# A change to a kernel

A Trainium2 kernel in Tile. Each change is traced through the code before it is run; then its result is given, and at the end why.

## The inputs

From the reference program:

~~~python
D_MODEL = 1024
BATCH = 1
SEQ = 256
DEPTH = 2
CHUNK = 64
Q_BLOCK = 128
SSD_HEADS = 8
SSD_HEAD_DIM = 64
SSD_WIDTH = SSD_HEADS * SSD_HEAD_DIM
SSD_GROUPS = 2
SSD_STATE = 128
SSD_CONV = 4
SSD_CHUNK = CHUNK
DIFF_HEADS = 4
DIFF_HEAD_DIM = 64
DIFF_V_DIM = 2 * DIFF_HEAD_DIM
DIFF_WIDTH = DIFF_HEADS * DIFF_V_DIM
ROT_DIM = DIFF_HEAD_DIM // 4
ROPE_THETA = 500000.0
MIX_WIDTH = SSD_WIDTH + DIFF_WIDTH
CONV_CH = SSD_WIDTH + 2 * SSD_GROUPS * SSD_STATE
QK_WIDTH = DIFF_HEADS * 2 * DIFF_HEAD_DIM
IN_SPLITS = (SSD_WIDTH, SSD_WIDTH + CONV_CH, SSD_WIDTH + CONV_CH + SSD_HEADS,
             SSD_WIDTH + CONV_CH + SSD_HEADS + QK_WIDTH,
             SSD_WIDTH + CONV_CH + SSD_HEADS + 2 * QK_WIDTH)
IN_COLS = SSD_WIDTH + CONV_CH + SSD_HEADS + 2 * QK_WIDTH + DIFF_WIDTH
D_FF = 2816
FFN_RES_WEIGHT = 0.5
DEEPNORM_ALPHA = (2 * DEPTH) ** 0.25
DEEPNORM_BETA = (8 * DEPTH) ** -0.25
N_SUB = 3
LN_EPS = 1e-5
~~~

The reference program's inputs, by name, type and shape:

~~~text
x: float32 [1, 256, 1024]
c: float32 [1, 1024]
positions: int32 [1, 256]
w_ada: float32 [2, 1024, 9216]
b_ada: float32 [2, 9216]
w_ffn_in: float32 [2, 2, 1024, 5632]
w_ffn_out: float32 [2, 2, 2816, 1024]
w_in: float32 [2, 1024, 3080]
conv_w: float32 [2, 4, 1024]
conv_b: float32 [2, 1024]
dt_bias: float32 [2, 8]
a_log: float32 [2, 8]
d_skip: float32 [2, 8]
ssd_norm_w: float32 [2, 512]
diff_lambda: float32 [2, 4, 64]
subln_w: float32 [2, 128]
w_out: float32 [2, 1024, 1024]
ln_g: float32 [2, 3, 1024]
ln_b: float32 [2, 3, 1024]
~~~

## The kernel

This version passes the check below. Parts that the changes do not touch are left out, as marked.

~~~python
import math
from contextlib import ExitStack
import numpy as np
import concourse.bass as bass
import concourse.tile as tile
from concourse import mybir
from concourse.masks import make_identity
from concourse._compat import with_exitstack
F32 = mybir.dt.float32
F32R = mybir.dt.float32r
I32 = mybir.dt.int32
AF = mybir.ActivationFunctionType
ALU = mybir.AluOpType
AX = mybir.AxisListType
PSUM = bass.MemoryType.PSUM
P = 128
D = 1024
KT = D // P
SEQ = 256
T = SEQ // P
DEPTH = 2
DFF = 2816
BC = 256
NB = DFF // BC
N_SUB = 3
ALPHA = (2 * DEPTH) ** 0.25
EPS = 1e-5
HEADS = 8
HD = 64
CHUNK = 64
ROPE_THETA = 500000.0
# ... lines 32 to 39 stand in the diff
    ctx: ExitStack,
    tc: tile.TileContext,
    x_in: bass.AP,
    c_in: bass.AP,
    positions: bass.AP,
    w_ada: bass.AP,
    b_ada: bass.AP,
# ... lines 47 to 61 left out
):
    nc = tc.nc
    V, S, G, PE = nc.vector, nc.scalar, nc.gpsimd, nc.tensor
    cp = ctx.enter_context(tc.tile_pool(name="cp", bufs=1))
    wp = ctx.enter_context(tc.tile_pool(name="wp", bufs=NW))
    rp = ctx.enter_context(tc.tile_pool(name="rp", bufs=NRAW))
    hp = ctx.enter_context(tc.tile_pool(name="hp", bufs=NDEF + LAG))
    tp = ctx.enter_context(tc.tile_pool(name="tp", bufs=2))
    sm = ctx.enter_context(tc.tile_pool(name="sm", bufs=3))
    pacc = ctx.enter_context(tc.tile_pool(name="pacc", bufs=2, space=PSUM))
    pgu = ctx.enter_context(tc.tile_pool(name="pgu", bufs=2, space=PSUM))
    pms = ctx.enter_context(tc.tile_pool(name="pms", bufs=2, space=PSUM))
    def wtile(shape, name, dt=F32):
        return wp.tile([P] + list(shape), dt, tag="w", name=name)
    def mps(name):
        return pms.tile([P, 512], F32, tag="ms", name=name)
    def gps(name):
        return pgu.tile([P, 512], F32, tag="gu", name=name)
    def aps(name):
        return pacc.tile([P, D], F32, tag="acc", name=name)
    def f(ap):
        return ap.bitcast(F32)
    def mm3(o, lh, ll, rh, rl, first, last):
        PE.matmul(o, lhsT=lh, rhs=rh, start=first, stop=False)
        PE.matmul(o, lhsT=lh, rhs=rl, start=False, stop=False)
        PE.matmul(o, lhsT=ll, rhs=rh, start=False, stop=last)
    def split(src, hi, lo):
        S.copy(hi, src)
        V.tensor_tensor(lo, src, f(hi), op=ALU.subtract)
    ident = cp.tile([P, P], F32, name="ident")
    make_identity(nc, ident)
    ones = cp.tile([P, P], F32, name="ones")
    G.memset(ones, 1.0)
    tri = cp.tile([P, P], F32, name="tri")
    G.affine_select(out=tri, in_=ones, compare_op=ALU.is_ge, fill=0.0, base=0,
                    pattern=[[1, P]], channel_multiplier=-1)
    gtm = cp.tile([P, P], F32, name="gtm")
    G.affine_select(out=gtm, in_=ones, compare_op=ALU.is_gt, fill=0.0, base=0,
                    pattern=[[-1, P]], channel_multiplier=1)
    neghalf = cp.tile([P, 16], F32, name="neghalf")
    G.memset(neghalf, -0.5)
    xs = cp.tile([P, T, D], F32, name="xs")
    uH = cp.tile([P, T, KT, P], F32R, name="uH")
    uL = cp.tile([P, T, KT, P], F32R, name="uL")
    def rstd(ms, n, name):
        r = sm.tile([P, 16], F32, tag="rs", name=name)
        G.tensor_tensor(r[:, :n], ms, neghalf[:, :n], op=ALU.pow)
        return r
    items = []
    pos = {"load": 0, "hi": 0, "lo": 0}
    raws, tiles, done = {}, {}, {}
    late = []
    def plan(kind, key, src):
        done[kind, key] = 2 * len(items) + 2
        items.append((kind, key, src))
    def issue_loads(upto):
        while pos["load"] < min(upto, len(items)):
            kind, key, src = items[pos["load"]]
            shape = [P, KT, BC] if kind == "cols" else [P, 2, D]
            raw = rp.tile(shape, F32, tag="raw", name=f"raw_{key}")
# ... lines 122 to 127 stand in the diff
        return raws[i][:, 4 * h:4 * h + 4, :] if kind == "cols" else raws[i][:, h, :]
    def hi_step():
# ... lines 130 to 136 stand in the diff
        hi = wtile(shape, f"h{key}_{h}", F32R)
        lo = wtile(shape, f"l{key}_{h}", F32R)
        tiles.setdefault((kind, key), []).append((hi, lo))
        S.copy(hi, raw_half(n))
        pos["hi"] += 1
        return True
    def hi(n):
        for _ in range(n):
            if pos["hi"] >= 2 * len(items) or pos["hi"] >= 2 * pos["load"] or not hi_step():
                return
    def step(n=1):
        for _ in range(n):
            k = pos["lo"]
            if k >= 2 * len(items):
                return
# ... lines 152 to 160 stand in the diff
                ht, lt = tiles[kind, key][h]
                V.tensor_tensor(lt, raw_half(k), f(ht), op=ALU.subtract)
            pos["lo"] += 1
            if h == 1:
                issue_loads(i + 1 + NRAW)
    def upto(kind, key):
        step(done[kind, key] - pos["lo"])
    def take(kind, key):
        upto(kind, key)
        return tiles.pop((kind, key))
    def flush():
        while late:
            late.pop(0)()
    cT = cp.tile([P, KT], F32, name="cT")
    bcol = []
    def setup_cond():
        crow = tp.tile([KT, P], F32, tag="row8", name="crow", bufs=1)
        nc.sync.dma_start(crow, c_in.rearrange("o (k p) -> (o k) p", p=P))
        brs = []
        for l in range(DEPTH):
            br = tp.tile([72, P], F32, tag=f"brow{l}", name=f"br{l}", bufs=1)
            brs.append(br)
            nc.sync.dma_start(br, b_ada[l].rearrange("(r p) -> r p", p=P))
        for t in range(T):
            nc.sync.dma_start(xs[:, t, :], x_in[0, t * P:(t + 1) * P, :])
        issue_loads(NRAW)
        pc = mps("pc")
        PE.transpose(pc[:, :KT], crow, ident[:KT, :KT])
        S.activation(cT, pc[:, :KT], AF.Silu)
        for l in range(DEPTH):
            pb = mps(f"pb{l}")
            PE.transpose(pb[:, :72], brs[l], ident[:72, :72])
            bt = cp.tile([P, 72], F32, name=f"bcol{l}")
# ... lines 194 to 201 stand in the diff
        return [(l, 3 * s + 2, q) for q in range(4)]
    def ada_step(key, raw, k):
        l, ch, q = key
        kt = 2 * q + k
        s, w = divmod(ch, 3)
        if kt == 0:
            adas[l, ch] = wtile([D], f"ada{l}_{ch}")
            if w == 2:
                G.memset(adas[l, ch], 0.0)
                nc.sync.dma_start(adas[l, ch][0:1, :], b_ada[l, ch * D:(ch + 1) * D].unsqueeze(0))
        acc = adas[l, ch]
        if kt == 0 and w < 2:
            V.tensor_scalar(acc, raw, cT[:, 0:1], None, op0=ALU.mult)
        else:
# ... lines 216 to 221 stand in the diff
            gr = wtile([D], f"gate{l}_{s}")
            gates[l, s] = gr
            half = 1.0 if s == 1 else 0.5
            for h in range(2):
                pp = mps(f"pg{l}_{s}_{h}")
# ... lines 227 to 320 stand in the diff
                fn()
        return gap
    H1 = lambda: hi(1)
    H2 = lambda: hi(2)
    ST = lambda: step(1)
    def form_a(o, t, w):
        for kt in range(KT):
            wh, wl = w[kt // 4]
            mm3(o, uH[:, t, kt, :], uL[:, t, kt, :], wh[:, kt % 4, :], wl[:, kt % 4, :], kt == 0, kt == KT - 1)
    def form_b(o, w, j):
        sl = slice(j * P, (j + 1) * P)
        for kt in range(KT):
            wh, wl = w[kt // 4]
            mm3(o, wh[:, kt % 4, sl], wl[:, kt % 4, sl], uH[:, :, kt, :], uL[:, :, kt, :], kt == 0, kt == KT - 1)
    class Ffn:
        def __init__(self, l, s, ada):
# ... lines 337 to 341 left out
            self.ada = list(ada)
        def plan_in(self, b):
            plan("cols", f"g{self.nm}_{b}", self.win[:, b * BC:(b + 1) * BC])
            plan("cols", f"u{self.nm}_{b}", self.win[:, DFF + b * BC:DFF + (b + 1) * BC])
        def plan_out(self, b):
            plan("rows", f"o{self.nm}_{b}", self.wout[b * BC:(b + 1) * BC, :])
        def plan(self):
            for b in range(NA):
                self.plan_in(b)
        def plan_rest(self):
            n = NB - NA - 1
            for b in range(NA, NB):
                self.plan_in(b)
                if b == NA:
                    for k in range(NA):
                        self.plan_out(k)
                else:
                    self.plan_out(b - 1)
                i = b - NA
                m = len(self.ada)
                lo_, hi_ = m * min(i, n) // n, m * min(i + 1, n) // n
                for a in self.ada[lo_:hi_]:
                    plan_ada(*a)
                self.mark = getattr(self, "mark", {})
                self.mark[b] = 2 * len(items)
            self.plan_out(NB - 1)
        def weights(self, b):
            return take("cols", f"g{self.nm}_{b}"), take("cols", f"u{self.nm}_{b}")
# ... lines 370 to 372 left out
        def evac(self, o, name):
            sg = tp.tile([P, BC], F32, tag="sg", name="sg" + name)
            S.activation(sg, o[:, 0:BC], AF.Silu)
# ... lines 376 to 378 left out
        def mm_a(self, t, b):
            if b not in self.wa:
                self.wa[b] = self.weights(b)
            o = gps(f"oa{self.nm}_{t}{b}")
# ... lines 383 to 385 left out
        def evac_a(self, t, b):
            self.oa[t, b] = self.evac(self.oa[t, b], f"a{self.nm}_{t}{b}")
        def turn_a(self, t, b):
            hf = self.oa.pop((t, b))
# ... lines 390 to 392 left out
            pt = mps(f"ph{self.nm}_{t}{b}")
            for j in range(2):
                PE.transpose(pt[:, j * P:(j + 1) * P], hf[:, j * P:(j + 1) * P], ident)
            ptv = pt[:, 0:BC].rearrange("p (j c) -> p j c", j=2)
            split(ptv, hH[:, :, t * P:(t + 1) * P], hL[:, :, t * P:(t + 1) * P])
        def start(self):
            for b in range(NA):
# ... lines 400 to 406 stand in the diff
                self.wos[b] = take("rows", f"o{self.nm}_{b}")
# ... lines 408 to 414 stand in the diff
        def out_both(self, b, j):
            self.out_mm(0, b, j)
            if b < NB - NDEF:
                self.out_mm(1, b, j)
        def rest(self, nxt):
            w0 = self.mark[NA]
            seq = [(1, b) for b in range(NA)]
            ev = [(0, b) for b in range(1, NA)] + seq
            prev = (0, 0)
            for i, (t, b) in enumerate(seq):
                self.mm_a(t, b)
                self.turn_a(*prev)
                self.evac_a(*ev[i])
                prev = ev[i]
                step((w0 - pos["lo"]) * (i + 1) // (len(seq) + 1))
                flush()
            for e in ev[len(seq):]:
                self.turn_a(*prev)
                self.evac_a(*e)
# ... lines 434 to 436 left out
            upto("rows", f"o{self.nm}_{0}")
# ... lines 438 to 440 left out
            rows = None
            for b in range(NA, NB):
                step(self.mark[b] - pos["lo"])
                w = self.weights(b)
                self.htile(b)
                if b == NB - 1:
                    rows = ln_rows(self.l, self.s)
                    target = done["rows", f"o{self.nm}_{b}"] + (4 if nxt else 0)
                else:
                    target = self.mark[b + 1]
                for j in range(2):
                    step((target - pos["lo"] + 1 - j) // (2 - j))
                    o = gps(f"ob{self.nm}_{b}{j}")
                    form_b(o[:, 0:BC], w[0], j)
                    form_b(o[:, BC:2 * BC], w[1], j)
                    self.out_both(b - 1, j)
                    hf = self.evac(o, f"b{self.nm}_{b}{j}")
# ... lines 458 to 468 stand in the diff
                return
            finish(self.l, self.s, 0, self.accs[0], rows, gaps({0: [H2], 1: [H1], 2: [ST], 3: [ST], 4: [ST], 5: [ST]}))
            nxt.start()
            finish(self.l, self.s, 1, self.accs[1], rows, gaps(nxt.gap1()))
    inv2pi = 1.0 / (2.0 * math.pi)
    cs_t = cp.tile([P, T, 2, 8], F32, name="cs_t")
    lam_t = cp.tile([P, DEPTH], F32, name="lam_t")
    nega = cp.tile([P, DEPTH * HEADS], F32, name="nega")
    dtb = cp.tile([P, DEPTH * HEADS], F32, name="dtb")
    dsk = cp.tile([P, DEPTH * HEADS], F32, name="dsk")
    def setup_mixer():
        inv = np.float32(ROPE_THETA) ** (-np.arange(8, dtype=np.float32) * np.float32(2.0) / np.float32(16))
        posi = sm.tile([P, T], I32, tag="posi", name="posi", bufs=1)
        for t in range(T):
            nc.sync.dma_start(posi[:, t:t + 1], positions[0:1, t * P:(t + 1) * P].rearrange("o p -> p o"))
        posf = sm.tile([P, T], F32, tag="posf", name="posf", bufs=1)
        V.tensor_copy(posf, posi)
        ang = sm.tile([P, T, 8], F32, tag="ang", name="ang", bufs=1)
        for j in range(8):
            V.tensor_scalar(ang[:, :, j], posf, float(inv[j]), None, op0=ALU.mult)
        MAGIC = 12582912.0
        kk = sm.tile([P, T, 8], F32, tag="kk", name="kk", bufs=1)
        V.tensor_scalar(kk, ang, inv2pi, None, op0=ALU.mult)
        V.tensor_scalar(kk, kk, MAGIC, None, op0=ALU.add)
        V.tensor_scalar(kk, kk, MAGIC, None, op0=ALU.subtract)
        c1 = 6.28125
        c2 = float(np.float32(np.float32((2 * math.pi - c1) * 2 ** 20).astype(np.int32)) / 2 ** 20)
        c3 = 2 * math.pi - c1 - c2
        for cc in (c1, c2, c3):
            V.scalar_tensor_tensor(ang, kk, -cc, ang, op0=ALU.mult, op1=ALU.add)
        V.tensor_scalar(ang, ang, 3.1415925, -3.1415925, op0=ALU.min, op1=ALU.max)
        S.activation(cs_t[:, :, 1, :], ang, AF.Sin)
        sh = sm.tile([P, T, 8], F32, tag="sh", name="sh", bufs=1)
        S.activation(sh, ang, AF.Sin, scale=0.5)
        V.tensor_tensor(sh, sh, sh, op=ALU.mult)
        V.tensor_scalar(cs_t[:, :, 0, :], sh, -2.0, 1.0, op0=ALU.mult, op1=ALU.add)
        nc.sync.dma_start(nega, a_log.rearrange("l h -> (l h)").partition_broadcast(P))
        nc.sync.dma_start(dtb, dt_bias.rearrange("l h -> (l h)").partition_broadcast(P))
        nc.sync.dma_start(dsk, d_skip.rearrange("l h -> (l h)").partition_broadcast(P))
        lt = wtile([DEPTH * 2, 2, 64], "dl")
        nc.sync.dma_start(lt.rearrange("p a b d -> p (a b d)"),
                          diff_lambda.rearrange("l r d -> (l r d)").partition_broadcast(P))
        S.activation(nega, nega, AF.Exp)
        V.tensor_scalar(nega, nega, -1.0, None, op0=ALU.mult)
        V.tensor_scalar(dsk, dsk, 0.5, None, op0=ALU.mult)
        V.tensor_tensor(lt[:, :, 0, :], lt[:, :, 0, :], lt[:, :, 1, :], op=ALU.mult)
        le = sm.tile([P, DEPTH * 2], F32, tag="le", name="le", bufs=1)
        V.tensor_reduce(le, lt[:, :, 0, :], axis=AX.X, op=ALU.add)
        S.activation(le, le, AF.Exp)
        for l in range(DEPTH):
            li = 0.8 - 0.6 * math.exp(-0.3 * l)
            V.tensor_tensor(lam_t[:, l:l + 1], le[:, 2 * l + 1:2 * l + 2], le[:, 2 * l:2 * l + 1], op=ALU.subtract)
# ... lines 521 to 527 stand in the diff
            self.qk = None
        def plan_cols(self, key, c0):
            plan("cols", key + self.nm, self.win[:, c0:c0 + BC])
        def plan(self):
# ... lines 532 to 543 stand in the diff
                plan("rows", f"w{q}{self.nm}", self.wo2d[q * 256:(q + 1) * 256, :])
        def proj(self, i, t):
            o = gps(f"oqk{self.nm}_{t}{i}")
            for j in range(2):
                k = 2 * i + j
                if k not in self.w:
                    self.w[k] = take("cols", f"qk{k}{self.nm}")
                form_a(o[:, j * BC:(j + 1) * BC], t, self.w[k])
            self.o[i, t] = o
        def evac(self, i, t):
            S.copy(self.qk[i][:, t, :], self.o.pop((i, t)))
        def start(self):
            self.qk = [wtile([T, 512], f"qk{self.nm}_{i}") for i in range(2)]
            for i in range(2):
                self.proj(i, 0)
        def gap1(self):
            return {1: [H1], 2: [lambda: self.evac(0, 0)], 3: [ST], 4: [ST]}
        def rest(self, nxt):
            mixer(self, nxt)
    def mixer(mx_, nxt):
        l, qk, nm = mx_.l, mx_.qk, mx_.nm
# ... lines 565 to 567 left out
        cvr = tp.tile([40, P], F32, tag="cvr", name="cvr" + nm, bufs=1)
        nc.sync.dma_start(cvr[0:32, :], conv_w[l].rearrange("i (c p) -> (i c) p", p=P))
        nc.sync.dma_start(cvr[32:40, :], conv_b[l].rearrange("(c p) -> c p", p=P))
        wdt = sm.tile([P, KT, HEADS], F32, tag="wdt", name="wdt" + nm, bufs=1)
        nc.sync.dma_start(wdt, win[:, DT0:DT0 + HEADS].rearrange("(k p) c -> p k c", p=P))
        snw = tp.tile([P, 512], F32, tag="snw", name="snw" + nm, bufs=1)
        nc.sync.dma_start(snw, ssd_norm_w[l].partition_broadcast(P))
        sbw = tp.tile([P, P], F32, tag="sbw", name="sbw" + nm, bufs=1)
        nc.sync.dma_start(sbw, subln_w[l].partition_broadcast(P))
        qkT = [wtile([4, SEQ], f"qkT{nm}_{i}") for i in range(2)]
        qT, kT = qkT
        def rope(i, t):
            qv = qk[i][:, t, :].rearrange("p (m d) -> p m d", m=8)
            tr = sm.tile([P, 4, 8, 8], F32, tag="rope", name=f"rope{nm}_{i}{t}", bufs=1)
            co = cs_t[:, t, 0, :].unsqueeze(1).broadcast_to([P, 8, 8])
            si = cs_t[:, t, 1, :].unsqueeze(1).broadcast_to([P, 8, 8])
# ... lines 584 to 590 left out
        def turn_qk(i, t):
            pt = mps(f"pqk{nm}_{i}{t}")
# ... lines 593 to 627 left out
        def sx(name):
            return sm.tile(bcs, F32, tag="sx", name=name + nm, bufs=6)
# ... lines 630 to 673 left out
        at = {}
        def scores_mm(t):
            nk = (t + 1) * P
            if t == 0:
                sc = aps(f"sc{nm}_0").rearrange("p (j h k) -> p j h k", j=2, h=4)
                scv = [sc[:, 0], sc[:, 1]]
            else:
                scv = [aps(f"sc{nm}_1{j}").rearrange("p (h k) -> p h k", h=4) for j in range(2)]
            at[t] = scv
            for j in range(2):
                for h in range(4):
                    PE.matmul(scv[j][:, h, :], lhsT=qT[64 * j:64 * j + 64, h, t * P:(t + 1) * P],
                              rhs=kT[64 * j:64 * j + 64, h, 0:nk], start=True, stop=True)
        def softmax(t):
            nk = (t + 1) * P
            scv = at[t]
            pr = [wtile([4, nk], f"pr{nm}_{t}{j}") for j in range(2)]
            mx = sm.tile([P, 8], F32, tag="mx", name=f"mx{nm}_{t}", bufs=2)
            ssum = sm.tile([P, 8], F32, tag="ss", name=f"ss{nm}_{t}", bufs=2)
            for j in range(2):
                V.memset(scv[j][0:CHUNK, :, nk - CHUNK:nk], -1e30)
                V.tensor_reduce(mx[:, 4 * j:4 * j + 4], scv[j], axis=AX.X, op=ALU.max)
                V.tensor_scalar(mx[:, 4 * j:4 * j + 4], mx[:, 4 * j:4 * j + 4], -0.125, None, op0=ALU.mult)
                for h in range(4):
                    S.activation(pr[j][:, h, :], scv[j][:, h, :], AF.Exp, bias=mx[:, 4 * j + h:4 * j + h + 1],
                                 scale=0.125, accum_out=ssum[:, 4 * j + h:4 * j + h + 1])
            at[t] = pr, ssum
# ... lines 701 to 709 left out
        def turn_a(t):
            aT = wtile([T, 4, P], f"aT{nm}_{t}")
            for kt in range(t + 1):
                pt = mps(f"paT{nm}_{t}{kt}")
# ... lines 714 to 717 left out
        def av(t, vt):
# ... lines 719 to 724 left out
            sq = wtile([512], f"sqo{nm}_{t}")
# ... lines 726 to 745 left out
        def gram():
            g_ = wtile([2, 3, P], "gm" + nm)
            for g in range(2):
                Bt, Ct = xcb[:, g, :], xcb[:, 2 + g, :]
                pg = mps(f"pgm{nm}_{g}")
# ... lines 751 to 758 left out
        def turn_x(t):
            pt = mps(f"pxs{nm}_{t}")
# ... lines 761 to 784 left out
        def carry():
# ... lines 786 to 793 left out
            V.tensor_tensor(xk[:, 1, :], xk[:, 1, :], yo, op=ALU.add)
        yvt = []
        def y_mm(t):
            mt = ssd.pop(t)
            pd = mps(f"pd{nm}_{t}")
            for h in range(HEADS):
                PE.matmul(pd[:, h * HD:(h + 1) * HD], lhsT=mt[:, h, :], rhs=xd[:, t, h * HD:(h + 1) * HD],
                          start=True, stop=True)
            if not yvt:
                yvt.append(wtile([T, 512], "yv" + nm))
            V.tensor_tensor(yvt[0][:, t, :], pd, xk[:, t, :], op=ALU.add)
        def gate_z(t):
            o = zv.pop(("z", t))
            yv = yvt[0][:, t, :]
            zt = wtile([512], f"zt{nm}_{t}")
            S.activation(zt, o, AF.Tanh, scale=0.5)
            V.scalar_tensor_tensor(zt, zt, 1.0, o, op0=ALU.add, op1=ALU.mult)
            V.tensor_tensor(yv, yv, zt, op=ALU.mult)
            sy = sm.tile([P, 2], F32, tag="sy", name=f"sy{nm}_{t}")
            for g in range(2):
                gs = slice(g * 256, (g + 1) * 256)
                S.activation(zt[:, gs], yv[:, gs], AF.Square, accum_out=sy[:, g:g + 1])
            V.tensor_scalar(sy, sy, 0.25 / 256.0, EPS, op0=ALU.mult, op1=ALU.add)
            r = rstd(sy, 2, f"ry{nm}_{t}")
            y = yc(t, 0)
            for g in range(2):
                gs = slice(g * 256, (g + 1) * 256)
                V.scalar_tensor_tensor(y[:, gs], yv[:, gs], r[:, g:g + 1], snw[:, gs], op0=ALU.mult, op1=ALU.mult)
        def to_feature(t, half):
            y = yc(t, half)
            pt = mps(f"py{nm}_{t}{half}")
            for k in range(4):
                PE.transpose(pt[:, k * P:(k + 1) * P], y[:, k * P:(k + 1) * P], ident)
            split(pt.rearrange("p (k c) -> p k c", k=4), uH[:, t, 4 * half:4 * half + 4, :],
                  uL[:, t, 4 * half:4 * half + 4, :])
        wo = {}
        accs = {}
        def proj(t, half):
            if t not in accs:
                accs[t] = aps(f"acc{nm}_{t}")
            for k in range(4 * half, 4 * half + 4):
                if k // 2 not in wo:
                    wo[k // 2] = take("rows", f"w{k // 2}{nm}")
                wh, wl = wo[k // 2][k % 2]
                for h in range(2):
                    cs = slice(h * 512, (h + 1) * 512)
                    mm3(accs[t][:, cs], uH[:, t, k, :], uL[:, t, k, :], wh[:, cs], wl[:, cs],
                        half == 1 and k == 4, half == 0 and k == 3)
        mx_.proj(0, 1)
        pcv = mps("pcv" + nm)
        PE.transpose(pcv[:, :40], cvr, ident[:40, :40])
        V.tensor_copy(cv.rearrange("p a b -> p (a b)"), pcv[:, :40])
        V.tensor_scalar(snw, snw, 0.5, None, op0=ALU.mult)
        V.tensor_scalar(sbw, sbw, 1.0 - lam_init, None, op0=ALU.mult)
        split(wdt, wdh, wdl)
        rope(0, 0)
        mx_.evac(1, 0)
        turn_qk(0, 0)
        step(2)
        rope(1, 0)
        mx_.proj(1, 1)
        mx_.w = {}
        turn_qk(1, 0)
        mx_.evac(0, 1)
        rope(0, 1)
        step(2)
        dtp = dt_mm()
        mx_.evac(1, 1)
        rope(1, 1)
        xbc_mm(2)
        turn_qk(0, 1)
        turn_qk(1, 1)
        dt_finish(*dtp)
        step(2)
        xbc_evac(2)
        scores_mm(0)
        xbc_mm(3)
        softmax(0)
        step(2)
        xbc_evac(3)
        scores_mm(1)
        xbc_mm(0)
        cums()
        softmax(1)
        step(2)
        xbc_evac(0)
        gm = gram()
        xbc_mm(1)
        seg_pre(0)
        combine(0)
        step(2)
        xbc_evac(1)
        turn_a(0)
        seg(0)
        tok_mm("v", 0)
        vt = wtile([T, 512], "vt" + nm)
        seg_pre(1)
        seg_mul(0)
        combine(1)
        S.copy(vt[:, 0, :], zv.pop(("v", 0)))
        turn_x(0)
        turn_x(1)
        step(2)
        seg(1)
        y_mm(0)
        tok_mm("v", 1)
        seg_mul(1)
        turn_a(1)
        S.copy(vt[:, 1, :], zv.pop(("v", 1)))
        av(0, vt)
        carry()
        step(2)
        y_mm(1)
        upto("cols", f"z0{nm}")
        tok_mm("z", 0)
        flush()
        av(1, vt)
        gate_z(0)
        to_feature(0, 1)
        step(2)
        tok_mm("z", 1)
        to_feature(1, 1)
        upto("rows", f"w3{nm}")
        gate_z(1)
        proj(0, 1)
        to_feature(0, 0)
        rows = ln_rows(l, s)
        proj(0, 0)
        to_feature(1, 0)
        proj(1, 1)
        proj(1, 0)
        step(4)
# ... lines 926 to 957 stand in the diff
def kernel(**inputs):
    import numpy as _np
    import concourse.bacc as _bacc
    import concourse.tile as _tile
    from concourse import mybir as _mybir
    from concourse.bass_utils import run_bass_kernel_spmd as _run
    nc = _bacc.Bacc("TRN2", target_bir_lowering=False, num_devices=1)
    arrays, args = {}, []
    for name in _INS:
        a = _np.ascontiguousarray(inputs[name])
        arrays[f"in_{name}_dram"] = a
        args.append(nc.dram_tensor(f"in_{name}_dram", a.shape, _mybir.dt.from_np(a.dtype), kind="ExternalInput").ap())
    for i, (shape, dtype) in enumerate(_OUTS):
        dt = _mybir.dt.from_np(_np.dtype(dtype))
        args.append(nc.dram_tensor(f"out_{i}_dram", shape, dt, kind="ExternalOutput").ap())
# ... lines 973 to 977 left out
~~~

## The check

Each version is built for the chip and then run in the instruction-level simulator with its race detector on. The run must end, and the outputs must be finite and agree with the reference within bounds. A version can fail by a data race, a semaphore race, a deadlock, NaN or inf, wrong values, a read of memory that it has not written, or a refusal by the build. The simulator fills memory that was never written with NaN and refuses most reads of bytes that still belong to an earlier tile. Tile gives a tile its slot at its first write; tiles of one tag take their slots in the order in which the code first writes them, while other ready work may be reordered; a deadlock over slots is found when the kernel is built.

## Change 1, to the kernel above

~~~diff
--- before.py
+++ after.py
@@ -32,8 +32,8 @@
 Z0, X0, DT0, Q0, K0, V0 = 0, 512, 1536, 1544, 2056, 2568
 NA = 2
 NDEF = 3
-NW = 31
-NRAW = 3
+NW = 26
+NRAW = 4
 LAG = 1
 @with_exitstack
 def kernel_body(
@@ -122,6 +122,13 @@
             nc.sync.dma_start(raw, src.rearrange("(k p) c -> p k c", p=P))
             raws[pos["load"]] = raw
             pos["load"] += 1
+    sel = []
+    for h in range(2):
+        sl = cp.tile([P, P], F32, name=f"sel{h}")
+        G.memset(sl, 0.0)
+        G.memset(sl[32 * h:32 * h + 2, :], 1.0)
+        G.memset(sl[64 + 32 * h:65 + 32 * h, :], 1.0)
+        sel.append(sl)
     def raw_half(n):
         i, h = divmod(n, 2)
         kind = items[i][0]
@@ -130,7 +137,7 @@
         n = pos["hi"]
         i, h = divmod(n, 2)
         kind, key, _ = items[i]
-        if kind == "ada":
+        if kind in ("ada", "adp"):
             return False
         issue_loads(i + 1)
         shape = [4, BC] if kind == "cols" else [D]
@@ -152,9 +159,9 @@
             i, h = divmod(k, 2)
             kind, key, _ = items[i]
             issue_loads(i + 1)
-            if kind == "ada":
+            if kind in ("ada", "adp"):
                 pos["hi"] = max(pos["hi"], k + 1)
-                ada_step(key, raw_half(k), h)
+                (ada_step if kind == "ada" else adp_step)(key, raw_half(k), h)
             else:
                 if pos["hi"] <= k:
                     hi_step()
@@ -194,8 +201,8 @@
             V.tensor_copy(bt, pb[:, :72])
             bcol.append(bt)
     mods, gates, adas = {}, {}, {}
-    def plan_ada(l, ch, q):
-        plan("ada", (l, ch, q), w_ada[l, q * 256:(q + 1) * 256, ch * D:(ch + 1) * D])
+    def plan_ada(l, ch, q, pe=False):
+        plan("adp" if pe else "ada", (l, ch, q), w_ada[l, q * 256:(q + 1) * 256, ch * D:(ch + 1) * D])
     def plan_mod(l, s):
         return [(l, 3 * s + w, q) for w in range(2) for q in range(4)]
     def plan_gate(l, s):
@@ -216,6 +223,58 @@
             V.scalar_tensor_tensor(acc, raw, cT[:, kt:kt + 1], acc, op0=ALU.mult, op1=ALU.add)
         if kt == KT - 1:
             late.append(lambda: ada_post(l, s, w, adas.pop((l, ch))))
+    adp = {"free": None}
+    def adp_step(key, raw, k):
+        l, ch, q = key
+        kt = 2 * q + k
+        s, w = divmod(ch, 3)
+        if kt == 0:
+            if (l, s) == (0, 0):
+                adp[l, ch] = gps(f"adp{l}_{ch}")
+            elif adp["free"] is None:
+                two = aps(f"adp{l}_{ch}")
+                adp[l, ch], adp["free"] = two[:, 0:512], two[:, 512:1024]
+            else:
+                adp[l, ch], adp["free"] = adp["free"], None
+            V.memset(adp[l, ch], 0.0)
+        pa = adp[l, ch]
+        for h in range(2):
+            j = 32 * (2 * k + h)
+            PE.matmul(pa[j:j + 1, :], lhsT=cT[:, kt:kt + 1], rhs=raw[:, h * 512:(h + 1) * 512],
+                      start=(q == 0), stop=(q == 3), tile_position=(0, j))
+        if kt == KT - 1:
+            late.append(lambda: adp_post(l, s, w, adp.pop((l, ch))))
+    def adp_post(l, s, w, pa):
+        ch = 3 * s + w
+        cpy = wtile([512], f"adc{l}_{ch}")
+        S.copy(cpy, pa)
+        if w == 2:
+            gr = wtile([D], f"gate{l}_{s}")
+            gates[l, s] = gr
+            half = 1.0 if s == 1 else 0.5
+            for h in range(2):
+                c0 = ch * D + h * 512
+                nc.sync.dma_start(cpy[32 * h + 1:32 * h + 2, :], b_ada[l, c0:c0 + 512].unsqueeze(0))
+            for h in range(2):
+                pp = mps(f"pg{l}_{s}_{h}")
+                PE.matmul(pp, lhsT=sel[h], rhs=cpy, start=True, stop=True)
+                V.tensor_scalar(gr[:, h * 512:(h + 1) * 512], pp, 1.0, half, op0=ALU.add, op1=ALU.mult)
+            return
+        pp = mps(f"pm{l}_{ch}")
+        for k in range(KT):
+            PE.matmul(pp[:, k:k + 1], lhsT=cpy[:, (k % 4) * P:(k % 4 + 1) * P], rhs=sel[k // 4][:, 0:1],
+                      start=True, stop=True)
+        mod_cols(l, s, w, pp)
+    def mod_cols(l, s, w, pp):
+        ch = 3 * s + w
+        if w == 0:
+            mods[l, s] = sm.tile([P, 2, KT], F32, tag="mod", name=f"mod{l}_{s}", bufs=3)
+        md = mods[l, s]
+        bc = bcol[l][:, ch * KT:(ch + 1) * KT]
+        if w == 0:
+            V.tensor_tensor(md[:, 0, :], pp[:, :KT], bc, op=ALU.add)
+        else:
+            V.scalar_tensor_tensor(md[:, 1, :], pp[:, :KT], 1.0, bc, op0=ALU.add, op1=ALU.add)
     def ada_post(l, s, w, acc):
         ch = 3 * s + w
         if w == 2:
@@ -227,94 +286,109 @@
                 PE.matmul(pp, lhsT=ones, rhs=acc[:, h * 512:(h + 1) * 512], start=True, stop=True)
                 V.tensor_scalar(gr[:, h * 512:(h + 1) * 512], pp, 1.0, half, op0=ALU.add, op1=ALU.mult)
             return
-        if w == 0:
-            mods[l, s] = sm.tile([P, 2, KT], F32, tag="mod", name=f"mod{l}_{s}", bufs=3)
-        md = mods[l, s]
         pp = mps(f"pm{l}_{ch}")
         for k in range(KT):
             PE.matmul(pp[:, k:k + 1], lhsT=acc[:, k * P:(k + 1) * P], rhs=ones[:, 0:1], start=True, stop=True)
-        bc = bcol[l][:, ch * KT:(ch + 1) * KT]
-        if w == 0:
-            V.tensor_tensor(md[:, 0, :], pp[:, :KT], bc, op=ALU.add)
-        else:
-            V.scalar_tensor_tensor(md[:, 1, :], pp[:, :KT], 1.0, bc, op0=ALU.add, op1=ALU.add)
+        mod_cols(l, s, w, pp)
+    HALF = (slice(0, 512), slice(512, 1024))
+    def add2(a2, name):
+        nm_ = sm.tile([P, 1], F32, tag="nm", name="nm" + name)
+        V.tensor_scalar(nm_, a2[:, 0:1], a2[:, 1:2], -1.0 / D, op0=ALU.add, op1=ALU.mult)
+        return nm_
+    def sum_sq(src, nmean, junk, name):
+        ss = sm.tile([P, 2], F32, tag="css", name="ss" + name)
+        for h in range(2):
+            S.activation(junk[:, HALF[h]], src[:, HALF[h]], AF.Square, bias=nmean, accum_out=ss[:, h:h + 1])
+        return ss
     def rstd_of(ss, name):
-        ve = sm.tile([P, 1], F32, tag="ve", name="ve" + name)
-        V.tensor_scalar(ve, ss, 1.0 / D, EPS, op0=ALU.mult, op1=ALU.add)
-        return rstd(ve, 1, "r" + name)
-    def neg_mean(sm_, name):
-        nm_ = sm.tile([P, 1], F32, tag="nm", name="nm" + name)
-        V.tensor_scalar(nm_, sm_, -1.0 / D, None, op0=ALU.mult)
-        return nm_
-    def centred_sq(src, nmean, junk, name):
-        ss = sm.tile([P, 1], F32, tag="css", name="ss" + name)
-        S.activation(junk, src, AF.Square, bias=nmean, accum_out=ss)
-        return ss
-    def modulate(l, s, t, nmean, junk, gap):
-        md = mods[l, s]
+        ve = sm.tile([P, 2], F32, tag="ve", name="ve" + name)
+        V.tensor_scalar(ve[:, 0:1], ss[:, 0:1], ss[:, 1:2], 1.0 / D, op0=ALU.add, op1=ALU.mult)
+        V.tensor_scalar(ve[:, 1:2], ve[:, 0:1], EPS, None, op0=ALU.add)
+        return rstd(ve[:, 1:2], 1, "r" + name)
+    def standardise(l, s, t, nmean, ss, gap, turn):
         nm = f"m{l}_{s}_{t}"
-        ss = centred_sq(xs[:, t, :], nmean, junk, nm)
-        gap(2)
         r = rstd_of(ss, nm)
         gap(3)
         xn = wtile([D], "xn" + nm)
         pts = []
         for h in range(2):
-            hs = slice(512 * h, 512 * (h + 1))
-            V.tensor_scalar(xn[:, hs], xs[:, t, hs], nmean[:, 0:1], r[:, 0:1], op0=ALU.add, op1=ALU.mult)
-            pt = mps(f"pt{nm}_{h}")
+            V.tensor_scalar(xn[:, HALF[h]], xs[:, t, HALF[h]], nmean[:, 0:1], r[:, 0:1], op0=ALU.add, op1=ALU.mult)
+            pt = turn(h)
             pts.append(pt)
             for k in range(4):
                 kk = 4 * h + k
                 PE.transpose(pt[:, k * P:(k + 1) * P], xn[:, kk * P:(kk + 1) * P], ident)
         gap(4)
+        return pts
+    def modulate(l, s, t, pts, gap):
+        md = mods[l, s]
+        nm = f"m{l}_{s}_{t}"
         for h in range(2):
             u = tp.tile([P, 4, P], F32, tag="u", name=f"u{nm}_{h}")
             for k in range(4):
                 kk = 4 * h + k
-                S.activation(u[:, k, :], pts[h][:, k * P:(k + 1) * P], AF.Identity,
-                             bias=md[:, 0, kk:kk + 1], scale=md[:, 1, kk:kk + 1])
+                src = pts[h][:, k * P:(k + 1) * P]
+                if k < 2:
+                    S.activation(u[:, k, :], src, AF.Identity, bias=md[:, 0, kk:kk + 1], scale=md[:, 1, kk:kk + 1])
+                else:
+                    V.tensor_scalar(u[:, k, :], src, md[:, 1, kk:kk + 1], md[:, 0, kk:kk + 1],
+                                    op0=ALU.mult, op1=ALU.add)
             split(u, uH[:, t, 4 * h:4 * h + 4, :], uL[:, t, 4 * h:4 * h + 4, :])
             gap(5 + h)
-    def modulate_first(t, gap):
+    def first_stats(t):
         nm = f"i{t}"
-        s1 = sm.tile([P, 1], F32, tag="s1", name="s1" + nm)
-        V.tensor_reduce(s1, xs[:, t, :], axis=AX.X, op=ALU.add)
-        nmean = neg_mean(s1, nm)
-        modulate(0, 0, t, nmean, aps("jk" + nm), gap)
+        s1 = sm.tile([P, 2], F32, tag="s1", name="s1" + nm)
+        for h in range(2):
+            V.tensor_reduce(s1[:, h:h + 1], xs[:, t, HALF[h]], axis=AX.X, op=ALU.add)
+        nmean = add2(s1, nm)
+        two = aps("pt" + nm)
+        ss = sum_sq(xs[:, t, :], nmean, two, nm)
+        return standardise(0, 0, t, nmean, ss, gaps({}), lambda h: two[:, HALF[h]])
     def ln_rows(l, s):
         lg = wtile([D], f"lg{l}_{s}")
         nc.sync.dma_start(lg, ln_g[l, s].partition_broadcast(P))
         lb = wtile([D], f"lb{l}_{s}")
         nc.sync.dma_start(lb, ln_b[l, s].partition_broadcast(P))
-        return lg, lb
+        slb = sm.tile([P, 1], F32, tag="slb", name=f"slb{l}_{s}", bufs=2)
+        S.activation(lb, lb, AF.Identity, accum_out=slb)
+        return lg, lb, slb
     def next_sub(l, s):
         if s < N_SUB - 1:
             return l, s + 1
         return (l + 1, 0) if l < DEPTH - 1 else None
     def finish(l, s, t, acc, rows, gap):
-        lg, lb = rows
+        lg, lb, slb = rows
         nm = f"p{l}_{s}_{t}"
         fg = wtile([D], "fg" + nm)
         gap(0)
-        V.tensor_tensor(fg, acc, gates[l, s], op=ALU.mult)
-        s1 = sm.tile([P, 1], F32, tag="s1", name="s1" + nm)
-        V.scalar_tensor_tensor(fg, xs[:, t, :], ALPHA, fg, op0=ALU.mult, op1=ALU.add, accum_out=s1)
-        nmean = neg_mean(s1, nm)
-        ss = centred_sq(fg, nmean, acc, nm)
-        V.scalar_tensor_tensor(fg, fg, nmean[:, 0:1], lg, op0=ALU.add, op1=ALU.mult)
+        s1 = sm.tile([P, 2], F32, tag="s1", name="s1" + nm)
+        for h in range(2):
+            hs = HALF[h]
+            V.tensor_tensor(fg[:, hs], acc[:, hs], gates[l, s][:, hs], op=ALU.mult)
+            V.scalar_tensor_tensor(fg[:, hs], xs[:, t, hs], ALPHA, fg[:, hs], op0=ALU.mult, op1=ALU.add,
+                                   accum_out=s1[:, h:h + 1])
+        nmean = add2(s1, nm)
+        ss = sum_sq(fg, nmean, acc, nm)
+        sq = sm.tile([P, 1], F32, tag="sq1", name="sq" + nm)
+        V.scalar_tensor_tensor(fg, fg, nmean[:, 0:1], lg, op0=ALU.add, op1=ALU.mult, accum_out=sq)
         r = rstd_of(ss, nm)
         gap(1)
         nx = next_sub(l, s)
         if nx is None:
-            for h in range(2):
-                hs = slice(512 * h, 512 * (h + 1))
+            for hs in HALF:
                 V.scalar_tensor_tensor(xs[:, t, hs], fg[:, hs], r[:, 0:1], lb[:, hs], op0=ALU.mult, op1=ALU.add)
                 nc.sync.dma_start(out[0, t * P:(t + 1) * P, hs], xs[:, t, hs])
             return
-        s2 = sm.tile([P, 1], F32, tag="s2", name="s2" + nm)
-        V.scalar_tensor_tensor(xs[:, t, :], fg, r[:, 0:1], lb, op0=ALU.mult, op1=ALU.add, accum_out=s2)
-        modulate(nx[0], nx[1], t, neg_mean(s2, "q" + nm), acc, gap)
+        n2 = sm.tile([P, 2], F32, tag="n2", name="n2" + nm)
+        V.tensor_scalar(n2[:, 0:1], sq, r[:, 0:1], slb[:, 0:1], op0=ALU.mult, op1=ALU.add)
+        V.tensor_scalar(n2[:, 1:2], n2[:, 0:1], -1.0 / D, None, op0=ALU.mult)
+        for hs in HALF:
+            V.scalar_tensor_tensor(xs[:, t, hs], fg[:, hs], r[:, 0:1], lb[:, hs], op0=ALU.mult, op1=ALU.add)
+        nmean = n2[:, 1:2]
+        ss = sum_sq(xs[:, t, :], nmean, acc, "q" + nm)
+        gap(2)
+        pts = standardise(nx[0], nx[1], t, nmean, ss, gap, lambda h: mps(f"pt{nm}_{h}"))
+        modulate(nx[0], nx[1], t, pts, gap)
     def gaps(table):
         def gap(i):
             for fn in table.get(i, ()):
@@ -400,7 +474,7 @@
                 self.mm_a(0, b)
         def gap1(self):
             return {1: [H1], 2: [lambda: self.evac_a(0, 0)], 3: [ST], 4: [ST]}
-        def out_mm(self, t, b, j):
+        def out_mm(self, t, b, j, halves=(0, 1)):
             if self.accs[t] is None:
                 self.accs[t] = aps(f"acc{self.nm}_{t}")
             if b not in self.wos:
@@ -408,7 +482,7 @@
             hH, hL = self.hts[b]
             wh, wl = self.wos[b][j]
             tk = slice(t * P, (t + 1) * P)
-            for h in range(2):
+            for h in halves:
                 cs = slice(h * 512, (h + 1) * 512)
                 mm3(self.accs[t][:, cs], hH[:, j, tk], hL[:, j, tk], wh[:, cs], wl[:, cs],
                     b == 0 and j == 0, b == NB - 1 and j == 1)
@@ -458,11 +532,13 @@
                     hH, hL = self.hts[b]
                     split(hf, hH[:, j, :], hL[:, j, :])
                     flush()
-            for j in range(2):
-                self.out_mm(0, NB - 1, j)
-            for b in range(NB - NDEF, NB):
+            for h in range(2):
                 for j in range(2):
-                    self.out_mm(1, b, j)
+                    self.out_mm(0, NB - 1, j, (h,))
+            for h in range(2):
+                for b in range(NB - NDEF, NB):
+                    for j in range(2):
+                        self.out_mm(1, b, j, (h,))
             if nxt is None:
                 for t in range(T):
                     finish(self.l, self.s, t, self.accs[t], rows, gaps({}))
@@ -521,7 +597,7 @@
             V.tensor_scalar(lam_t[:, l:l + 1], lam_t[:, l:l + 1], li, None, op0=ALU.subtract)
     class Mixer:
         def __init__(self, l, ada):
-            self.l, self.ada = l, list(ada)
+            self.l, self.ada = l, ada
             self.win, self.wo2d = w_in[l], w_out[l]
             self.nm = f"x{l}"
             self.w, self.o = {}, {}
@@ -532,12 +608,15 @@
             for i, c0 in enumerate((Q0, Q0 + BC, K0, K0 + BC)):
                 self.plan_cols(f"qk{i}", c0)
         def plan_rest(self):
-            for b in (2, 3, 0, 1):
+            early, ada = self.ada
+            for n, b in enumerate((2, 3, 0, 1)):
                 self.plan_cols(f"c{b}", X0 + b * BC)
+                for a in early[2 * n:2 * n + 2]:
+                    plan_ada(*a, pe=True)
             for i in range(2):
                 self.plan_cols(f"v{i}", V0 + i * BC)
-            for a in self.ada:
-                plan_ada(*a)
+            for a in ada:
+                plan_ada(*a, pe=True)
             for i in range(2):
                 self.plan_cols(f"z{i}", Z0 + i * BC)
             for q in (2, 3, 0, 1):
@@ -926,32 +1005,29 @@
         finish(l, s, 0, accs[0], rows, gaps({0: [H2], 1: [H1], 2: [ST], 3: [ST], 4: [ST], 5: [ST]}))
         nxt.start()
         finish(l, s, 1, accs[1], rows, gaps(nxt.gap1()))
-    if True:
-        subs = []
-        for l in range(DEPTH):
-            m = [plan_mod(l, s) for s in range(N_SUB)]
-            g = [plan_gate(l, s) for s in range(N_SUB)]
-            if l + 1 < DEPTH:
-                after = plan_mod(l + 1, 0) + plan_gate(l + 1, 0)
-            else:
-                after = []
-            first = m[1] + g[0] + m[2] if l == 0 else m[1] + m[2]
-            subs += [Ffn(l, 0, first), Mixer(l, g[1]), Ffn(l, 2, g[2] + after)]
-        for a in plan_mod(0, 0):
-            plan_ada(*a)
-        n0 = 2 * len(items)
-        for sub in subs:
-            sub.plan()
-            sub.plan_rest()
-        setup_cond()
-        step(n0)
-        flush()
-        setup_mixer()
-        modulate_first(0, gaps({3: [H1]}))
-        subs[0].start()
-        modulate_first(1, gaps(subs[0].gap1()))
-        for i, sub in enumerate(subs):
-            sub.rest(subs[i + 1] if i + 1 < len(subs) else None)
+    subs = []
+    for l in range(DEPTH):
+        m = [plan_mod(l, s) for s in range(N_SUB)]
+        g = [plan_gate(l, s) for s in range(N_SUB)]
+        after = plan_mod(l + 1, 0) if l + 1 < DEPTH else []
+        subs += [Ffn(l, 0, m[1] + g[0]), Mixer(l, (m[2], g[1])), Ffn(l, 2, g[2] + after)]
+    for a in plan_mod(0, 0):
+        plan_ada(*a, pe=True)
+    n0 = 2 * len(items)
+    for sub in subs:
+        sub.plan()
+        sub.plan_rest()
+    setup_cond()
+    pts = [first_stats(t) for t in range(T)]
+    step(n0)
+    flush()
+    setup_mixer()
+    hi(2)
+    modulate(0, 0, 0, pts[0], gaps({}))
+    subs[0].start()
+    modulate(0, 0, 1, pts[1], gaps({5: [lambda: subs[0].evac_a(0, 0)]}))
+    for i, sub in enumerate(subs):
+        sub.rest(subs[i + 1] if i + 1 < len(subs) else None)
 _INS = ['x', 'c', 'positions', 'w_ada', 'b_ada', 'w_ffn_in', 'w_ffn_out', 'w_in', 'conv_w', 'conv_b',
         'dt_bias', 'a_log', 'd_skip', 'ssd_norm_w', 'diff_lambda', 'subln_w', 'w_out', 'ln_g', 'ln_b']
 _OUTS = [((1, 256, 1024), 'float32')]
~~~

### Trace

1. The diff, hunk by hunk.
- NW 31→26, NRAW 3→4: slots of tags "w" (4 KiB each) and "raw" (8 KiB each).
- `sel`: two [128,128] constants in `cp`, filled by GpSimd memsets.
- `hi_step`, `step`: new item kind "adp", sent to `adp_step`.
- `plan_ada(pe=)`: chooses the kind.
- `adp_step`, `adp_post`, `mod_cols`: PE row accumulation in PSUM, tags "gu" and "acc"; copy to a "w" tile; matmuls with `sel` into "ms".
- LN helpers: sums in halves, [P,2] statistics, `slb`, `n2`, `first_stats`, `standardise`, `modulate`.
- `out_mm(halves)`: tail order by bank.
- `Mixer`: pair (early, ada), planned with `pe=True`.
- Driver: `first_stats` before `step(n0)`, modulation afterwards.

2. Space. "w" falls by 5·4 = 20 KiB, "raw" grows by 8 KiB, and `sel` adds 1 KiB, so the total falls apart from small statistics. Whether 26 "w" slots suffice depends partly on left-out lines, so it stays open.

3. Does `sel` match the rows? `j = 32 * (2 * k + h)`: k=0 gives rows 0 and 32, k=1 gives rows 64 and 96. `sel[0]` has ones at rows 0, 1, 64 and `sel[1]` at 32, 33, 96. Half h therefore sums rows 32h and 64+32h, plus bias row 32h+1, which the DMA fills for w == 2 and which is the memset's zero otherwise. Every memset precedes its use. The values agree.

4. Are the PSUM accumulation bits right in `adp_step`? `V.memset(adp[l, ch], 0.0)` writes the full bank. At q=0, k=0 the start matmuls hit quadrants 0 and 1; at q=0, k=1, quadrants 2 and 3. Each quadrant thus gets its start exactly once. For q=1..3 start is false, so rows accumulate. The Trainium skill's PSUM page says a start clears the bank over the written quadrants only and leaves untouched data alone, so rows other than j keep zero. `S.copy(cpy, pa)` reads all 128 partitions, all written. Output partitions 0/32/64/96 match the column tile positions. Closed.

5. Does raw have the right shape? For "adp" the load shape is `[P, 2, D]` and `raw_half` returns `raws[i][:, h, :]`, which is [128,1024]. Row block kt = 2q+k matches `cT[:, kt:kt+1]`. Closed.

6. Startup. `first_stats` takes both "acc" slots, for t=0 and t=1; they live until `modulate`. The prologue ch 0 and 1 have (l, s) == (0,0) and use `gps`, two slots of "gu", freed by the posts in `flush()`. `subs[0].start()` then takes "gu". No further "acc" tile is written until both `modulate` calls have been issued. Closed.

7. LN arithmetic. `n2` is sum((fg + nmean)·lg)·r + sum(lb), scaled by -1/D, the negative mean of the new xs. `ve` is (ss0+ss1)/D, then + EPS. `add2` is (a0+a1)·(-1/D). Each statistic column is written before its read. In `out_mm` the start test is per bank on b == 0, j == 0, and the tail loop visits every (b, j) for each bank. Closed.

8. Who shares the "acc" halves? The allocation is:
`elif adp["free"] is None: two = aps(...); adp[l, ch], adp["free"] = two[:, 0:512], two[:, 512:1024]`, otherwise `adp[l, ch], adp["free"] = adp["free"], None`.
Each Mixer plans three accumulators: early = m[2] gives ch 6 and ch 7, and g[1] gives ch 5. Layer 0 by hand:
- ch 6: free is None, tile adp0_6, free = its upper half.
- ch 7: takes that half, free = None.
- ch 5: free is None, tile adp0_5, free = upper half of adp0_5.
No fourth user exists in layer 0. `Ffn.plan_rest` calls `plan_ada(*a)` without `pe`, so Ffn(0,2), with g[2] and plan_mod(1,0), and Ffn(1,0) never touch `adp`. Layer 1, ch 6: free is not None, so it takes the upper half of adp0_5. Its `V.memset`, matmuls and `S.copy` are accesses of a layer 0 tile, two sub-layers later.

9. Is adp0_5 released before then? A tile's release depends on all its accessors, and these include layer 1's ch 6 `S.copy(cpy, pa)`. The "acc" tag has `bufs=2`, so one of its two slots is held from layer 0's mixer until layer 1's mixer.

10. First question: does layer 0's mixer still finish with one slot? `accs[0]` of the mixer takes the other slot. `accs[1]` waits until `finish(l, s, 0, ...)` stops using accs[0]; its last use there is as junk of `sum_sq(xs[:, t, :], nmean, acc, ...)`, which needs nothing from accs[1]. Work that is ready may be reordered, so this can proceed.

11. Ffn(0,2) is different. `out_both` issues `out_mm(0, b, j)` and, for b < NB - NDEF = 11 - 3 = 8, `out_mm(1, b, j)`. accs[0] takes the sole free slot and needs products through b=10 before `finish` can release it. accs[1] needs a second slot at b=0. The held one is released only by layer 1's mixer; the other only by finish of accs[0].
Could accs[0] run ahead to b=10 with all of accs[1] deferred? The hidden tiles `hts[b]` come from `hp`, `bufs=NDEF + LAG` = 4, and each is read by `out_mm(1, b, j)` too. A later hidden tile therefore waits on `out_mm(1, 0, j)`, which waits on accs[1]. The tag line of `htile` is left out, but the pool size is printed. Output weights are also read by both token blocks and occupy "w" slots that later weights need.

12. Could layer 1's ch 6 accesses come early and release the slot? They need their own raw tiles. Raw tiles rotate through 4 slots in item order, and each cols or rows item is consumed into "w" tiles (26 slots) that Ffn(0,2) and Ffn(1,0) matmuls must read first. Those matmuls are behind the stall. The cycle is closed: accs[1] waits for adp0_5, adp0_5 for layer 1's weight stream, that stream for accs[1].

13. Remaining place: scores in layer 0. adp0_6 holds one slot while sc_1 needs two tiles; sc_10 is consumed by softmax j=0 without any need of sc_11, so the second tile follows in the same slot. This is tight but no cycle by itself.

14. Weighing. Arithmetic, rows and accumulation bits hold. The odd count of three accumulators per mixer leaves a half of adp0_5 live across layers, with only two "acc" slots and an FFN that needs both. That follows on every schedule, and a slot deadlock is found at build, before any value or stale read could show. A stale-bytes refusal is the less likely alternative, since release waits for all accessors. The forecast is a deadlock over the "acc" slots.

Verdict before the run: it deadlocks (chance of passing: 4 in 100).

### Result

The version deadlocked.

~~~text
DeadlockException: Deadlock detected!
Tile accx0_1_3822 (needed by I-3823, InstMatmult from kernel.py::85) is waiting for a slot of tag 'acc' of pool 'pacc' (bufs=2); all of that tag's slots are held by accx0_0_3733, adp0_5_3346.
Tile lu02_0_1_3886 (needed by I-3888, InstTensorTensor from kernel.py::169) is waiting for a slot of tag 'w' of pool 'wp' (bufs=26); all of that tag's slots are held by gate0_1_3594, hg02_0_0_3871, hg02_0_1_3875, hu02_0_0_3881, hu02_0_1_3885, hw0x0_0_3771, hw0x0_1_3775, hw1x0_0_3793, hw1x0_1_3797, hw2x0_0_3645, hw2x0_1_3649, hw3x0_0_3711, hw3x0_1_3715, lb0_1_3767, lg02_0_0_3872, lg02_0_1_3876, lg0_1_3765, lu02_0_0_3882, lw0x0_0_3772, lw0x0_1_3776, lw1x0_0_3794, lw1x0_1_3798, lw2x0_0_3646, lw2x0_1_3650, lw3x0_0_3712, lw3x0_1_3716.
Tile raw_u02_2_3889 (needed by I-3890, InstDMACopy from kernel.py::122) is waiting for a slot of tag 'raw' of pool 'rp' (bufs=4); all of that tag's slots are held by raw_g02_1_3779, raw_g02_2_3879, raw_u02_0_3719, raw_u02_1_3801.
If the tiles on a line above must be live at the same time, raise bufs= for their tag or give some of them another tag.
  line 1049, in kernel: with _tile.TileContext(nc) as tc:
~~~

## Trying a fix

Steps 8 and 9 found it: adp0_5_3346 is the layer 0 tile whose upper half waits for layer 1. With accx0_0_3733 it fills bufs=2, so accx0_1_3822 stalls already in layer 0's mixer; tags w and raw back up behind it. The allocating line must keep no half after ch 5.

~~~diff
--- before.py
+++ after.py
@@ -234,5 +234,5 @@
             elif adp["free"] is None:
                 two = aps(f"adp{l}_{ch}")
-                adp[l, ch], adp["free"] = two[:, 0:512], two[:, 512:1024]
+                adp[l, ch], adp["free"] = two[:, 0:512], (two[:, 512:1024] if w < 2 else None)
             else:
                 adp[l, ch], adp["free"] = adp["free"], None
~~~

Ch 6 still lends its upper half to ch 7, while ch 5 keeps none, so adp0_5 ends at its own S.copy and accx0_1 gets that slot; proj(1, ...) can then release the w0 to w3 weights. Layer 1 now opens adp1_6 and adp1_5, as layer 0 does. Open risks are the 26 w slots in the later sub-layers and values that no run has tested, yet layer 0 scheduled up to this stall. Chance of passing: 73 in 100.

The patched version passed the check.

The run confirms that this one edit lifts the stall, and that 26 "w" slots and the bounds hold for the later sub-layers; the patched version was not run on a chip. The patch cures the fault for the check. It gives up the sharing of ch 5's spare half with layer 1's ch 6, which now opens its own tile. Clearing `adp["free"]` in `adp_post` at `w == 2` would be another place to mend it.

## Why change 1 failed

The deciding rule is that a tile's slot is freed only after every access of the tile, through whatever view and however much later in the code. Step 9 of the trace applies it, and the holder in the message bears it out. A half kept in a Python variable and used again later in the code prolongs the whole tile's life. The starting kernel was protected because it kept these sums in "w" tiles, with no `adp` tile.

On a chip. The build stops while the instructions are being ordered, so no program exists and nothing reaches a chip.

The trace in hindsight. The forecast of a deadlock over the "acc" slots was right, and steps 8 and 9 decided it. Step 10 is false: "which needs nothing from accs[1]" and "this can proceed". `finish` must write `fg`, a "w" tile that comes in the code after `lu02_0_1`, while 16 of the 26 "w" slots hold output weights that accs[1] must still read. So the stall comes in layer 0's mixer. Step 11 put it one sub-layer later, in Ffn(0,2), with "accs[0] takes the sole free slot", a point never reached; its `hts` argument also leaned on the left-out `htile` line. Step 12's cycle through the weight stream holds in kind. Step 8 miscounts when it puts layer 1's accesses "two sub-layers later": layer 1's mixer is three sub-layers after layer 0's, with Ffn(0,2) and Ffn(1,0) in between. Step 2's open doubt is settled by the patched version: 26 "w" slots suffice once the half is no longer kept.

To carry over. When a change packs two accumulators into one pool tile and keeps the spare half in a variable, count the users per round: an odd count carries the tile into the next round. Then check whether the work that must free the other slot needs a tile of another tag whose slots are held by the work that waits.
